# A change to a kernel

A Trainium2 kernel in raw Bass. Each change is traced through the code before it is run; then its result is given, and at the end why.

## The inputs

From the reference program:

~~~python
D_MODEL = 2048
BATCH = 1
SEQ = 256
DEPTH = 2
HEAD_DIM = 128
D_MIX = D_MODEL
A_VDIM = 2 * HEAD_DIM
A_HEADS = (D_MIX // 2) // A_VDIM
B_HEADS = (D_MIX // 4) // HEAD_DIM
C_HEADS = (D_MIX // 4) // HEAD_DIM
IDX_HEADS = 16
IDX_DIM = 128
D_FF = 4 * D_MODEL
N_BUCKETS = 32
MAX_DISTANCE = 128
N_BIAS_HEADS = A_HEADS + C_HEADS
TOPK_CAP = 256
Q_BLOCK = 128
ALPHA = (2 * DEPTH) ** 0.25
INIT_BETA = (8 * DEPTH) ** -0.25
LN_EPS = 1e-5
RMS_EPS = 1e-5
NEG_INF = -1e30
SPLIT_SIZES = [
    A_HEADS * 2 * HEAD_DIM,
    A_HEADS * 2 * HEAD_DIM,
    A_HEADS * A_VDIM,
    B_HEADS * HEAD_DIM,
    B_HEADS * HEAD_DIM,
    B_HEADS * HEAD_DIM,
    C_HEADS * HEAD_DIM,
    C_HEADS * HEAD_DIM,
    C_HEADS * HEAD_DIM,
    IDX_HEADS * IDX_DIM,
    IDX_DIM,
    IDX_HEADS,
]
N_IN = sum(SPLIT_SIZES)
SPLIT_POINTS = [int(v) for v in np.cumsum(SPLIT_SIZES)[:-1]]
kernel_name = 'hybrid_diff_stickbreak_dsa_deepnorm'
_drawn_inputs = setup_inputs
def setup_inputs(seed: int = 0) -> dict:
    key = jax.random.key(seed)
    ks = jax.random.split(key, 16)
    f32 = jnp.float32
    x = jax.random.normal(ks[0], (BATCH, SEQ, D_MODEL), f32)
    w_in = jax.random.normal(ks[1], (DEPTH, D_MODEL, N_IN), f32) * D_MODEL ** -0.5
    w_out = jax.random.normal(ks[2], (DEPTH, D_MIX, D_MODEL), f32) * (D_MIX ** -0.5 * INIT_BETA)
    lam_vecs = jax.random.normal(ks[3], (DEPTH, 4, HEAD_DIM), f32) * 0.1
    a_norm_g = 1.0 + 0.02 * jax.random.normal(ks[4], (DEPTH, A_VDIM), f32)
    b_norm_g = 1.0 + 0.02 * jax.random.normal(ks[5], (DEPTH, B_HEADS * HEAD_DIM), f32)
    c_norm_g = 1.0 + 0.02 * jax.random.normal(ks[6], (DEPTH, C_HEADS * HEAD_DIM), f32)
    idx_k_norm_g = 1.0 + 0.02 * jax.random.normal(ks[7], (DEPTH, IDX_DIM), f32)
    idx_k_norm_b = 0.02 * jax.random.normal(ks[8], (DEPTH, IDX_DIM), f32)
    ln1_g = 1.0 + 0.02 * jax.random.normal(ks[9], (DEPTH, D_MODEL), f32)
    ln1_b = 0.02 * jax.random.normal(ks[10], (DEPTH, D_MODEL), f32)
    w_up = jax.random.normal(ks[11], (DEPTH, D_MODEL, D_FF), f32) * D_MODEL ** -0.5
    w_down = jax.random.normal(ks[12], (DEPTH, D_FF, D_MODEL), f32) * (D_FF ** -0.5 * INIT_BETA)
    ln2_g = 1.0 + 0.02 * jax.random.normal(ks[13], (DEPTH, D_MODEL), f32)
    ln2_b = 0.02 * jax.random.normal(ks[14], (DEPTH, D_MODEL), f32)
    rel_bias = 0.2 * jax.random.normal(ks[15], (N_BUCKETS, N_BIAS_HEADS), f32)
    return {'x': x, 'w_in': w_in, 'w_out': w_out, 'lam_vecs': lam_vecs,
            'a_norm_g': a_norm_g, 'b_norm_g': b_norm_g, 'c_norm_g': c_norm_g,
            'idx_k_norm_g': idx_k_norm_g, 'idx_k_norm_b': idx_k_norm_b,
            'ln1_g': ln1_g, 'ln1_b': ln1_b, 'w_up': w_up, 'w_down': w_down,
            'ln2_g': ln2_g, 'ln2_b': ln2_b, 'rel_bias': rel_bias}
def setup_inputs(seed=0):
    import zlib
    import numpy as np
    out = dict(_drawn_inputs(seed))
    spreads = {}
    factors = {'a_norm_g': 7.092, 'b_norm_g': 7.67, 'c_norm_g': 6.163, 'idx_k_norm_b': 2.836}
    for name, (base, spread) in spreads.items():
        noise = np.random.default_rng([zlib.crc32(name.encode()), seed]).standard_normal(out[name].shape)
        drawn = base * np.exp(spread * noise) if base else spread * noise
        out[name] = __import__('jax').numpy.asarray(drawn.astype(out[name].dtype))
    for name, factor in factors.items():
        out[name] = (out[name] * factor).astype(out[name].dtype)
    return out
~~~

## The kernel

This version passes the check below. Parts that the changes do not touch are left out, as marked.

~~~python
import math
from contextlib import ExitStack
import concourse.bass as bass
import numpy as np
from concourse import mybir
F32 = mybir.dt.float32
F32R = mybir.dt.float32r
ALU = mybir.AluOpType
ACT = mybir.ActivationFunctionType
AX_X = mybir.AxisListType.X
P = 128
LN_EPS = 1e-5
# ... lines 13 to 15 left out
N_BUCKETS = 32
# ... lines 17 to 19 left out
COLS = 512
PAIR = 2
RING = 4
WARM = 9
WARM_FIRST = 4
AHEAD = 2
def bucket_of(dist):
    half = N_BUCKETS // 2
# ... lines 28 to 32 left out
def build(nc, x, w_in, w_out, lam_vecs, a_norm_g, b_norm_g, c_norm_g, idx_k_norm_g, idx_k_norm_b,
          ln1_g, ln1_b, w_up, w_down, ln2_g, ln2_b, rel_bias, out):
    _, SEQ, D = x.shape
    DEPTH, _, N_IN = w_in.shape
    D_FF = w_up.shape[2]
# ... lines 38 to 43 left out
    ALPHA = (2 * DEPTH) ** 0.25
    LAM_INIT = [0.8 - 0.6 * math.exp(-0.3 * layer) for layer in range(DEPTH)]
    KT = D // P
    UNITS = KT // PAIR
    TT = SEQ // P
    HC = COLS // P
    LOAD = 4
    LOADS = KT // LOAD
# ... lines 52 to 57 left out
    IDX_CHUNKS = IDX_HEADS // HC
# ... lines 59 to 62 left out
    IKW, IDX0 = 1, 2
# ... lines 64 to 73 left out
    N_OUT = D // COLS
    OUT0 = N_PROJ
    MLP0 = OUT0 + N_OUT
    QUARTERS = D_FF // D
    UPS = D // COLS
    Q_CHUNKS = UPS + N_OUT
    NC = MLP0 + QUARTERS * Q_CHUNKS
# ... lines 81 to 84 left out
    ALL = DEPTH * NC
    KIND, WIDTH = [], []
    for layer in range(DEPTH):
        KIND += [k for k, _, _ in PROJ] + ["token"] * N_OUT
        WIDTH += [w for _, _, w in PROJ] + [COLS] * (NC - N_PROJ)
        for quarter in range(QUARTERS):
            KIND += ["token" if quarter == 0 and j == 0 else "feature" for j in range(UPS)] + ["token"] * N_OUT
    CLOSING = [c % NC in (LAST_OUT, LAST_DOWN) for c in range(ALL)]
    OPENING = [c > 0 and c % NC in (0, MLP0) for c in range(ALL)]
    BANKS, USES, used = [], [], [0] * HC
# ... lines 95 to 102 left out
    FEATS = [sum(k == "feature" for k in KIND[:c]) for c in range(ALL)]
    UPS_BEFORE = [sum(KIND[d] == "feature" and d % NC >= MLP0 for d in range(c)) for c in range(ALL)]
    HID_L = QUARTERS * KT - (HC - TT)
    N_SOFT = (G - 1) * TT
# ... lines 107 to 112 stand in the diff
        return TT * p + t + 1
    def norm_count(n, t, j):
        return 2 * LOADS * n + LOADS * t + j + 1
    def hidden_count(layer, quarter, k):
        n = k + 1 if quarter > 0 else TT if k < HC else TT + k - HC + 1
        return layer * HID_L + (quarter * KT - (HC - TT) if quarter > 0 else 0) + n
    with ExitStack() as ctx:
        def sb(name, shape, dt=F32):
            return ctx.enter_context(nc.sbuf_tensor(name, shape, dt))
        def sem(name):
            return ctx.enter_context(nc.semaphore(name))
        raw = sb("raw", [P, KT, COLS])
        w_hi = sb("w_hi", [P, RING * PAIR, COLS], F32R)
        w_lo = sb("w_lo", [P, RING * PAIR, COLS], F32R)
        act_a = sb("act_a", [P, KT, 2, SEQ], F32R)
        act_b = sb("act_b", [P, KT, 2, SEQ], F32R)
        y = sb("y", [P, TT, D])
        q_t = sb("q_t", [P, HC, SEQ])
        k_t = sb("k_t", [P, HC, SEQ])
        v_r = sb("v_r", [P, TT, COLS])
        half = sb("half", [P, HC, SEQ])
# ... lines 134 to 158 left out
        park = sb("park", [P, 2 * PAIR, COLS], F32R)
# ... lines 160 to 164 left out
        pw = ctx.enter_context(nc.psum_tensor("pw", [P, HC, COLS], F32))
        pa = ctx.enter_context(nc.psum_tensor("pa", [P, HC, COLS], F32))
# ... lines 167 to 172 left out
        rows = work[:, 0:1024].rearrange("p (t n) -> p t n", t=TT)
# ... lines 174 to 181 left out
        lam_products = work[:, 3072:3072 + 2 * HD].rearrange("p (m d) -> p m d", d=HD)
        key_raw = [k_t[:].rearrange("p h t -> p (h t)")[:, 0:LOAD * KW].rearrange("p (k n) -> p k n", n=KW),
                   gains[:, 2 * HD:2 * HD + LOAD * KW].rearrange("p (k n) -> p k n", n=KW),
# ... lines 185 to 190 stand in the diff
        x_landed = [sem(f"x_landed{p}") for p in range(len(PIECES))]
        first_k_landed = sem("first_k_landed")
        first_k_hi = sem("first_k_hi")
        first_k_lo = sem("first_k_lo")
        landed = [sem(f"landed{s}") for s in range(LOADS)]
        key_landed = [sem(f"key_landed{s}") for s in range(LOADS)]
        key_norm_landed = sem("key_norm_landed")
        first_landed = [sem(f"first_landed{u}") for u in range(UNITS)]
        hi_ready = sem("hi_ready")
        lo_ready = sem("lo_ready")
        unit_free = sem("unit_free")
        bank_full = [sem(f"bank_full{b}") for b in range(HC)]
# ... lines 203 to 207 left out
        offset_done = sem("offset_done")
        out_ready = [[sem(f"out_ready{t}_{j}") for j in range(LOADS)] for t in range(TT)]
        xt_ps = sem("xt_ps")
        a_hi = sem("a_hi")
        a_ready = sem("a_ready")
        mix_hi = sem("mix_hi")
        mix_ready = sem("mix_ready")
# ... lines 215 to 220 stand in the diff
        kidx_seed = sem("kidx_seed")
        kidx_ready = sem("kidx_ready")
# ... lines 223 to 261 left out
        dve_step = sem("dve_step")
# ... lines 263 to 265 left out
        class Steps:
            def __init__(self, eng, semaphore):
                self.eng, self.sem, self.n = eng, semaphore, 0
            def did(self, ins):
                ins.then_inc(self.sem, 1)
                self.n += 1
            def wait(self):
                self.eng.wait_ge(self.sem, self.n)
        OPEN_HOME = [("park", 0, None), ("act_b", 0, 1), ("act_b", 1, 3), ("ring", 0, 4), ("ring", 1, 5), ("act_b", 2, 5),
                     ("ring", 2, 6), ("ring", 3, 7)]
        OPEN_IN_SLOT = [u for u, (where, _, _) in enumerate(OPEN_HOME) if where == "ring"]
        def unit_home(c, u, lo):
            if CLOSING[c] and u < RING:
                return act_a[:, LOAD * u + PAIR * lo:LOAD * u + PAIR * (lo + 1)].rearrange("p k a t -> p k (a t)")
            slot = u % RING
            if OPENING[c]:
                where, slot, _ = OPEN_HOME[u]
                if where == "park":
                    return park[:, PAIR * lo:PAIR * (lo + 1)]
                if where == "act_b":
# ... lines 286 to 292 stand in the diff
            return unit_home(c, u, 1)
        def raw_unit(c, u):
# ... lines 295 to 301 stand in the diff
            if CLOSING[c] and u < RING:
                return c - N_OUT, UNITS - 1
            if CLOSING[c]:
                return c - 1, u
            if OPENING[c]:
                v = OPEN_HOME[u][2]
# ... lines 308 to 314 stand in the diff
        def _(sp):
            in_v = w_in.rearrange("l (k p) n -> l p k n", p=P)
            out_v = w_out.rearrange("l (k p) n -> l p k n", p=P)
            up_v = w_up.rearrange("l (k p) (q n) -> l q p k n", p=P, q=QUARTERS)
# ... lines 319 to 330 stand in the diff
                for dst, src in ((g_ik, idx_k_norm_g), (b_ik, idx_k_norm_b)):
                    nc.sync.dma_start(dst, src[layer:layer + 1, :].broadcast_to([P, src.shape[1]])).then_inc(key_norm_landed, 16)
            def load_offsets():
                for layer in range(DEPTH):
                    for i, src in enumerate((ln1_b, ln2_b)):
                        n = 2 * layer + i
                        if n < 2 * DEPTH - 1:
                            nc.sync.dma_start(half[n * KT:(n + 1) * KT, 0, 0:P],
                                              src[layer:layer + 1, :].rearrange("l (k p) -> (l k) p", p=P)).then_inc(b_landed, 16)
# ... lines 340 to 346 stand in the diff
                    .then_inc(lam_landed, 16)
            _, col0, width0 = PROJ[0]
            def load_x(p):
                cols = slice(PIECES[p][0] * P, PIECES[p][1] * P)
                nc.sync.dma_start(y[:, :, cols], x_v[:, :, cols]).then_inc(x_landed[p], 16)
            nc.sync.dma_start(raw[:, 0:1, :], in_v[0, :, 0:1, col0:col0 + width0]).then_inc(first_k_landed, 16)
            load_x(0)
            load_x(1)
            nc.sync.dma_start(raw[:, 1:PAIR, :], in_v[0, :, 1:PAIR, col0:col0 + width0]).then_inc(first_landed[0], 16)
            for u in range(1, UNITS):
                ks = slice(PAIR * u, PAIR * (u + 1))
                nc.sync.dma_start(raw[:, ks, :], in_v[0, :, ks, col0:col0 + width0]).then_inc(first_landed[u], 16)
                if u in (1, 3, 5):
                    load_x(2 + u // 2)
            for layer in range(DEPTH):
# ... lines 362 to 374 left out
                for n in range(N_OUT):
                    for s in range(LOADS):
                        k = MIX_ROWS[s]
                        load(layer * NC + OUT0 + n, s, out_v[layer, :, k:k + LOAD, n * COLS:(n + 1) * COLS])
# ... lines 379 to 387 stand in the diff
            for t in range(TT):
                for j in range(LOADS):
                    cols = slice(j * COLS, (j + 1) * COLS)
                    sp.wait_ge(out_ready[t][j], 1)
                    nc.sync.dma_start(out_x[:, t, cols], y[:, t, cols]).then_inc(stored, 16)
            sp.wait_ge(stored, 16 * LOADS * TT)
        @block.gpsimd
        def _(pool):
            n_step = 0
            def mask(dst, cols, compare, base, mult, step_, fill, init):
                nonlocal n_step
                nc.gpsimd.memset(dst, init).then_inc(pool_step, 1)
# ... lines 400 to 430 left out
            def load_ln(layer, g, b):
                for dst, src in ((ln_g, g), (ln_b, b)):
                    nc.gpsimd.dma_start(dst, src[layer:layer + 1, :].broadcast_to([P, D])).then_inc(ln_landed, 16)
            for layer in range(DEPTH):
                pool.wait_ge(mix_ready, TT * G * (layer + 1))
                load_ln(layer, ln1_g, ln1_b)
                pool.wait_ge(offset_done, TT * LOADS * (2 * layer + 1))
# ... lines 438 to 440 left out
            for j in range(LOADS):
                pool.wait_ge(gained, norm_count(n, 0, j))
                cols = slice(j * COLS, (j + 1) * COLS)
                nc.gpsimd.tensor_tensor(y[:, 0, cols], y[:, 0, cols], ln_b[:, cols], ALU.add).then_inc(out_ready[0][j], 1)
        @block.tensor
        def _(pe):
            def wait_bank(c, b):
                if USES[c][b] > 0:
                    pe.wait_ge(bank_free[b], USES[c][b])
# ... lines 450 to 456 stand in the diff
                    cols = slice(n * P, (n + 1) * P)
                    both = pw[:, b, 0:2 * n_tok].rearrange("p (a t) -> p a t", a=2)
                    for i in range(PAIR):
                        k = PAIR * u + i
# ... lines 461 to 465 left out
                    if u == UNITS - 1:
                        last.then_inc(bank_full[b], 1)
                if u < UNITS - 1:
                    last.then_inc(unit_free, 1)
            def token_k(c, u, t, src, i):
                hi, lo, width, b = unit_hi(c, u), unit_lo(c, u), WIDTH[c], BANKS[c][t]
                k = PAIR * u + i
                x_hi, x_lo = src[:, k, 0, t * P:(t + 1) * P], src[:, k, 1, t * P:(t + 1) * P]
# ... lines 474 to 476 left out
            def token_tile(c, u, t, src):
# ... lines 478 to 480 left out
                for i in range(PAIR):
                    last = token_k(c, u, t, src, i)
                if u == UNITS - 1:
                    last.then_inc(bank_full[b], 1)
# ... lines 485 to 491 stand in the diff
                        wait_bank(c, b)
                    for i in range(PAIR):
                        k = PAIR * u + i
                        both = w_hi[:, u % RING * PAIR + i, 0:2 * KW]
                        nc.tensor.matmul(pw[:, b, 0:2 * KW], act_a[:, k, 0, t * P:(t + 1) * P], both, start=(k == 0), stop=False)
                        last = nc.tensor.matmul(pw[:, b, 0:KW], act_a[:, k, 1, t * P:(t + 1) * P], both[:, 0:KW],
                                                start=False, stop=(k == KT - 1))
                    if u == UNITS - 1:
                        last.then_inc(bank_full[b], 1)
# ... lines 501 to 509 stand in the diff
                if n >= HC:
                    pe.wait_ge(a_ready, n - HC + 1)
# ... lines 512 to 579 left out
            def turn_probs(layer, g):
                heads = HC if KINDS[g] == "C" else 2
                for t in range(TT):
                    if KINDS[g] == "C":
                        pe.wait_ge(exp_done, N_SOFT * layer + TT * g + t + 1)
                        src = (S0, S1)[t]
                    else:
                        pe.wait_ge(diff_ready, TT * (2 * layer + g - 1) + t + 1)
                        src = (pd0, pd1)[t]
# ... lines 589 to 614 left out
            def turn_rows(layer, g):
                for t in range(TT):
                    pe.wait_ge(rows_ready, TT * (G * layer + g) + t + 1)
                    for i in range(HC):
                        last = nc.tensor.transpose(pa[:, 2 + t, i * P:(i + 1) * P], rows[:, t, i * P:(i + 1) * P], ident[:])
                    last.then_inc(ot_ps, 1)
            def close_block(c, e):
# ... lines 622 to 628 stand in the diff
            def open_block(c, e):
# ... lines 630 to 636 stand in the diff
                        if t == 0:
                            if u == 0:
                                turn_x(e, 0, LOADS - 1)
                            if u >= UNITS - 3:
# ... lines 641 to 695 left out
            def mlp(layer):
                for quarter in range(QUARTERS):
                    for j in range(Q_CHUNKS):
                        c = layer * NC + MLP0 + quarter * Q_CHUNKS + j
                        if OPENING[c]:
                            open_block(c, 2 * layer + 1)
                            continue
# ... lines 703 to 709 stand in the diff
                                    turn_hidden(layer, u - 4)
                                continue
                            if j == UPS:
                                pe.wait_ge(b_ready, hidden_count(layer, quarter, PAIR * u + 1))
# ... lines 714 to 728 left out
        def _(act):
            steps = Steps(act, act_step)
            nc.scalar.preload_act_table_set("natural_log_exp_and_others")
            def split_hi(c, u):
                if c == 0:
                    if u > 0:
# ... lines 735 to 745 stand in the diff
                i = 0
# ... lines 747 to 753 stand in the diff
                    act.wait_ge(bank_full[b], USES[c][b] + 1)
                    n_tok = SEQ - FROM[c]
                    nc.scalar.activation(half[:, n, FROM[c]:SEQ], pw[:, b, n_tok:2 * n_tok], ACT.Copy).then_inc(half_copied, 1)
            def hidden_hi(c):
                k0 = HC * ((c % NC - MLP0) % Q_CHUNKS)
                for n in range(HC):
                    act.wait_ge(hid_ready, HC * UPS_BEFORE[c] + n + 1)
                    nc.scalar.activation(act_b[:, k0 + n, 0, :], hidden[:, n, :], ACT.Copy).then_inc(b_hi, 1)
            def turned_hidden_hi(layer, t):
                act.wait_ge(ht_ps, TT * layer + t + 1)
                nc.scalar.activation(act_b[:, 0:HC, 0, t * P:(t + 1) * P], pa[:, t, :].rearrange("p (i t) -> p i t", i=HC),
                                     ACT.Copy).then_inc(b_hi, 1)
            def take_first(p, t):
                act.wait_ge(xt_ps, first_count(p, t))
                k0, k1 = PIECES[p]
                nc.scalar.activation(act_a[:, k0:k1, 0, t * P:(t + 1) * P],
                                     pa[:, (TT * p + t) % HC, 0:(k1 - k0) * P].rearrange("p (i t) -> p i t", i=k1 - k0),
                                     ACT.Copy).then_inc(a_hi, 1)
# ... lines 772 to 790 left out
            def index_relu(layer, i):
                for t in range(TT):
# ... lines 793 to 796 left out
                    lo, hi = (0, 1) if t == 0 else (1, 3)
# ... lines 798 to 825 left out
            def square_sums(layer, g):
                kind = KINDS[g]
                for t in range(TT):
# ... lines 829 to 831 left out
                    for h in range(2 if kind == "A" else 1):
                        w = COLS // 2 if kind == "A" else COLS
                        src = (rows if kind == "C" else pa)[:, t, h * w:(h + 1) * w]
# ... lines 835 to 849 left out
            def centre(n, t, j):
                act.wait_ge(rstd_ready, TT * n + t + 1)
                piece = y[:, t, j * COLS:(j + 1) * COLS]
# ... lines 853 to 941 left out
            def mlp(layer):
                for j in range(QUARTERS * Q_CHUNKS):
                    c = layer * NC + MLP0 + j
                    if OPENING[c]:
                        open_block(c, 2 * layer)
                        continue
# ... lines 948 to 955 stand in the diff
                            copy_halves(c - 1)
                            hidden_hi(c - 1)
# ... lines 958 to 963 left out
        def _(dve):
            steps = Steps(dve, dve_step)
            V = nc.vector
            def did(ins):
                steps.did(ins)
            def split_lo(c, u):
# ... lines 970 to 978 stand in the diff
                for n, b in enumerate(BANKS[c]):
                    dve.wait_ge(half_copied, HC * FEATS[c] + n + 1)
                    V.tensor_tensor(dst[:, n, FROM[c]:SEQ], pw[:, b, 0:SEQ - FROM[c]], half[:, n, FROM[c]:SEQ], ALU.add) \
                        .then_inc(bank_free[b], 1)
            def take_values(c, t):
                b = BANKS[c][t]
                full(c, b)
                V.tensor_copy(v_r[:, t, :], pw[:, b, :]).then_inc(bank_free[b], 1)
            def take_hidden(c):
                k0 = HC * ((c % NC - MLP0) % Q_CHUNKS)
                layer, quarter = c // NC, (c % NC - MLP0) // Q_CHUNKS
                for n, b in enumerate(BANKS[c]):
                    dve.wait_ge(half_copied, HC * FEATS[c] + n + 1)
                    V.tensor_tensor(hidden[:, n, :], pw[:, b, 0:SEQ], half[:, n, :], ALU.add).then_inc(bank_free[b], 1)
                    dve.wait_ge(bank_free[b], USES[c][b] + 1)
                    V.scalar_tensor_tensor(out=hidden[:, n, :], in0=hidden[:, n, :], scalar=0.0, in1=hidden[:, n, :],
                                           op0=ALU.max, op1=ALU.mult).then_inc(hid_ready, 1)
                for n in range(HC):
                    k = k0 + n
                    dve.wait_ge(b_hi, hidden_count(layer, quarter, k))
                    V.tensor_tensor(act_b[:, k, 1, :], hidden[:, n, :], act_b[:, k, 0, :].bitcast(F32), ALU.subtract) \
                        .then_inc(b_ready, 1)
            def take_hidden_rows(c, t):
# ... lines 1002 to 1004 left out
                steps.wait()
                V.tensor_tensor(hidden_rows[:, t, :], hidden_rows[:, t, :], pw[:, b, :], ALU.mult).then_inc(bank_free[b], 1)
                dve.wait_ge(bank_free[b], USES[c][b] + 1)
                dve.sem_inc(rows_relu, 1)
            def turned_hidden_lo(layer, t):
                dve.wait_ge(b_hi, HID_L * layer + t + 1)
# ... lines 1011 to 1017 stand in the diff
                if first:
                    if c >= MLP0:
                        dve.wait_ge(offset_done, TT * LOADS * (c // NC * 2 + (c % NC >= MLP0)))
                    V.scalar_tensor_tensor(out=piece, in0=piece, scalar=ALPHA, in1=pw[:, b, :], op0=ALU.mult, op1=ALU.add) \
                        .then_inc(bank_free[b], 1)
                else:
                    V.tensor_tensor(piece, piece, pw[:, b, :], ALU.add).then_inc(bank_free[b], 1)
                if with_stats:
                    dve.wait_ge(bank_free[b], USES[c][b] + 1)
                    did(V.bn_stats(stats[:, t, n, :], piece))
            def take_first_lo(p, t):
                dve.wait_ge(a_hi, first_count(p, t))
                k0, k1 = PIECES[p]
                V.tensor_tensor(act_a[:, k0:k1, 1, t * P:(t + 1) * P],
                                pa[:, (TT * p + t) % HC, 0:(k1 - k0) * P].rearrange("p (i t) -> p i t", i=k1 - k0),
                                act_a[:, k0:k1, 0, t * P:(t + 1) * P].bitcast(F32), ALU.subtract).then_inc(a_ready, 1)
# ... lines 1034 to 1051 left out
            def residual_offset(n, i):
                t, j = divmod(i, LOADS)
                cols = slice(j * COLS, (j + 1) * COLS)
                dve.wait_ge(gained, norm_count(n, t, j))
                V.tensor_tensor(y[:, t, cols], y[:, t, cols], ln_b[:, cols], ALU.add).then_inc(offset_done, 1)
# ... lines 1057 to 1074 left out
            def gain(n, t, j):
                cols = slice(j * COLS, (j + 1) * COLS)
# ... lines 1077 to 1079 left out
            def last_gain(n, t, j):
                cols = slice(j * COLS, (j + 1) * COLS)
# ... lines 1082 to 1084 left out
            def last_offset(n, t, j):
                cols = slice(j * COLS, (j + 1) * COLS)
# ... lines 1087 to 1158 left out
            def logits(layer, g, t):
# ... lines 1160 to 1162 left out
                first = SEQ - n
# ... lines 1164 to 1200 left out
            def finish_rows(layer, g):
# ... lines 1202 to 1209 left out
                for t in range(TT):
                    parts = 2 if kind == "A" else 1
                    w = COLS // parts
                    for h in range(parts):
                        src = (rows if kind == "C" else pa)[:, t, h * w:(h + 1) * w]
# ... lines 1215 to 1292 left out
            def mixer(layer):
                for lc in range(MLP0):
# ... lines 1295 to 1304 left out
                    for u in range(UNITS):
# ... lines 1306 to 1331 left out
                        at = (lc - IDX0 - IDX_CHUNKS) * UNITS + u - 7
# ... lines 1333 to 1361 left out
            def mlp(layer):
                for j in range(QUARTERS * Q_CHUNKS):
                    c = layer * NC + MLP0 + j
                    if OPENING[c]:
                        open_block(c, 2 * layer)
                        continue
# ... lines 1368 to 1379 stand in the diff
                            if u >= UNITS - TT:
# ... lines 1381 to 1390 stand in the diff
            for layer in range(DEPTH):
                did(V.memset(one_less[:, layer:layer + 1], 1.0 - LAM_INIT[layer]))
                did(V.memset(neg_init[:, layer:layer + 1], -LAM_INIT[layer]))
            steps.wait()
# ... lines 1395 to 1427 left out
~~~

## The check

Each version is built for the chip and then run in the instruction-level simulator with its race detector on. The run must end, and the outputs must be finite and agree with the reference within bounds. A version can fail by a data race, a semaphore race, a deadlock, NaN or inf, wrong values, a read of memory that it has not written, or a refusal by the build. The simulator fills memory that was never written with NaN and refuses most reads of bytes that still belong to an earlier tile.

## Change 1, to the kernel above

~~~diff
--- before.py
+++ after.py
@@ -107,6 +107,22 @@
     PIECES = [(0, PAIR)] + [(PAIR, HC)] + [(HC * j, HC * (j + 1)) for j in range(1, LOADS)]
     TURN_AT = [None, None, 0, 2, 4]
     FIRST_SPLITS = [(0,), (1, 2), (3, 4), (5, 6), (7,)]
+    FIRST = [c % NC >= MLP0 and (c % NC - MLP0) % Q_CHUNKS in (UPS, UPS + 2) and c % NC + 2 < NC for c in range(ALL)]
+    SECOND = [c > 0 and FIRST[c - 1] for c in range(ALL)]
+    PAIR_ROWS = [[2, 0, 3, 1], [8, 9, 10, 11]]
+    SEVEN_SLOTS = (1, 3)
+    PAIR_STEP = HC
+    FIRST_UNITS = [(s, part) for s in range(LOADS) for part in range(4 if s in SEVEN_SLOTS else 2)]
+    NU = [len(FIRST_UNITS) if FIRST[c] else UNITS for c in range(ALL)]
+    BASE = np.cumsum([0] + NU).tolist()
+    FREED = np.cumsum([0] + [NU[c] - (not FIRST[c]) for c in range(ALL)]).tolist()
+    PAIRS_BEFORE = [sum(FIRST[:c]) for c in range(ALL)]
+    def unit_slot(c, u):
+        return FIRST_UNITS[u] if FIRST[c] else (u // PAIR, u % PAIR)
+    def slot_end(c, s):
+        return BASE[c] + sum(unit_slot(c, u)[0] <= s for u in range(NU[c]))
+    def sevens_before(c, s):
+        return len(SEVEN_SLOTS) * PAIRS_BEFORE[c] + SEVEN_SLOTS.index(s)
     def x_count(e, t, j):
         return TT * len(PIECES) + 2 * LOADS * (e - 1) + LOADS * t + j + 1
     def first_count(p, t):
@@ -185,6 +201,13 @@
                    half[:, 1:HC, :].rearrange("p h t -> p (h t)")[:, 0:LOAD * KW].rearrange("p (k n) -> p k n", n=KW),
                    q_t[:, :, ALL_KEYS:ALL_KEYS + KW]]
         b_rows = half[0:(2 * DEPTH - 1) * KT, 0, 0:P]
+        sums_13 = v_r[:]
+        sums_24 = q_t[:].rearrange("p h t -> p (h t)").rearrange("p (i n) -> p i n", n=COLS)
+        early = v_r[:, 0, :].rearrange("p (w t) -> p w t", t=SEQ)
+        forms = q_t[:].rearrange("p h t -> p (h t)").rearrange("p (f w t) -> p f w t", f=4, t=P)
+        forms_hi, forms_lo = [park[:, PAIR * i:PAIR * (i + 1)].rearrange("p a n -> p (a n)").rearrange("p (f w t) -> p f w t", f=4, t=P)
+                              for i in range(2)]
+        part_a, part_b = [half[:, PAIR * i:PAIR * (i + 1), :].rearrange("p h t -> p (h t)") for i in range(2)]
         hidden = k_t
         hidden_rows = v_r
         vec = work[:, 0:3072].rearrange("p (h j) -> p h j", h=N_BIAS)
@@ -215,6 +238,13 @@
         rows_relu = sem("rows_relu")
         ht_ps = sem("ht_ps")
         hid_ready = sem("hid_ready")
+        sums_ready = sem("sums_ready")
+        forms_ready = sem("forms_ready")
+        forms_split = sem("forms_split")
+        forms_lo_ready = sem("forms_lo_ready")
+        seven_full = sem("seven_full")
+        seven_free = sem("seven_free")
+        first_part = sem("first_part")
         b_hi = sem("b_hi")
         b_ready = sem("b_ready")
         kidx_var = sem("kidx_var")
@@ -286,7 +316,8 @@
                     return act_b[:, LOAD * slot + PAIR * lo:LOAD * slot + PAIR * (lo + 1)].rearrange("p k a t -> p k (a t)")
             if c % NC == IKW:
                 return w_hi[:, slot * PAIR:(slot + 1) * PAIR, lo * KW:(lo + 1) * KW]
-            return (w_lo if lo else w_hi)[:, slot * PAIR:(slot + 1) * PAIR, 0:WIDTH[c]]
+            n = 1 if FIRST[c] and unit_slot(c, u)[1] == 3 else PAIR
+            return (w_lo if lo else w_hi)[:, slot * PAIR:slot * PAIR + n, 0:WIDTH[c]]
         def unit_hi(c, u):
             return unit_home(c, u, 0)
         def unit_lo(c, u):
@@ -295,7 +326,11 @@
             if c % NC == IKW:
                 i = PAIR * u % LOAD
                 return key_raw[PAIR * u // LOAD][:, i:i + PAIR, :]
-            return raw[:, PAIR * u:PAIR * (u + 1), 0:WIDTH[c]]
+            s, part = unit_slot(c, u)
+            if FIRST[c] and s in SEVEN_SLOTS:
+                return (raw[:, LOAD * s:LOAD * (s + 1):2, :], sums_13, sums_24, raw[:, LOAD * s + 3:LOAD * (s + 1), :])[part]
+            at = LOAD * s + PAIR * part
+            return raw[:, at:at + PAIR, 0:WIDTH[c]]
         def raw_loads(c):
             return sum(d % NC != IKW for d in range(1, c + 1))
         def before_unit(c, u):
@@ -308,7 +343,7 @@
                 return (c - 1, v) if v is not None else (-1, 0)
             if u >= RING:
                 return c, u - RING
-            return c - 1, OPEN_IN_SLOT[u] if c > 0 and OPENING[c - 1] else u + RING
+            return c - 1, OPEN_IN_SLOT[u] if c > 0 and OPENING[c - 1] else u + NU[c - 1] - RING
         x_v = x.rearrange("o (t p) n -> p (o t) n", p=P)
         block = ctx.enter_context(nc.Block())
         @block.sync
@@ -319,12 +354,15 @@
             down_v = w_down.rearrange("l (q k p) n -> l q p k n", p=P, q=QUARTERS)
             def load(c, s, src):
                 before = c - 2 if c % NC == IKW + 1 else c - 1
-                sp.wait_ge(lo_ready, before * UNITS + LOAD // PAIR * (s + 1))
-                nc.sync.dma_start(raw[:, LOAD * s:LOAD * (s + 1), 0:WIDTH[c]], src).then_inc(landed[s], 16)
+                sp.wait_ge(lo_ready, slot_end(before, s))
+                dst = raw[:, LOAD * s:LOAD * (s + 1), 0:WIDTH[c]]
+                if FIRST[c] or SECOND[c]:
+                    dst = dst.rearrange("p (a b) n -> p a (b n)", a=2)
+                nc.sync.dma_start(dst, src).then_inc(landed[s], 16)
             def load_keys(layer):
                 c = layer * NC + IKW
                 if layer > 0:
-                    sp.wait_ge(unit_free, c * (UNITS - 1) - 2 * (UNITS - 1))
+                    sp.wait_ge(unit_free, FREED[c - 2])
                 for s in range(LOADS):
                     nc.sync.dma_start(key_raw[s], in_v[layer, :, LOAD * s:LOAD * (s + 1), I_K:END]).then_inc(key_landed[s], 16)
             def load_key_norm(layer):
@@ -340,7 +378,7 @@
             def load_gains(layer):
                 if layer > 0:
                     sp.wait_ge(rows_ready, TT * G * layer)
-                sp.wait_ge(lo_ready, (layer * NC + IKW + 1) * UNITS)
+                sp.wait_ge(lo_ready, BASE[layer * NC + IKW + 1])
                 for dst, src in ((g_a, a_norm_g), (g_b, b_norm_g), (g_c, c_norm_g)):
                     nc.sync.dma_start(dst, src[layer:layer + 1, :].broadcast_to([P, src.shape[1]])).then_inc(gains_landed, 16)
                 nc.sync.dma_start(lam_in, lam_vecs.rearrange("l m d -> l (m d)")[layer:layer + 1, :].broadcast_to([P, 4 * HD])) \
@@ -379,9 +417,13 @@
                 for quarter in range(QUARTERS):
                     for j in range(Q_CHUNKS):
                         w, n = (up_v, j) if j < UPS else (down_v, j - UPS)
+                        c = layer * NC + MLP0 + quarter * Q_CHUNKS + j
                         for s in range(LOADS):
-                            load(layer * NC + MLP0 + quarter * Q_CHUNKS + j, s,
-                                 w[layer, quarter, :, LOAD * s:LOAD * (s + 1), n * COLS:(n + 1) * COLS])
+                            rows, cols = slice(LOAD * s, LOAD * (s + 1)), slice(n * COLS, (n + 1) * COLS)
+                            if FIRST[c] or SECOND[c]:
+                                k, n0 = PAIR_ROWS[SECOND[c]][s], n - SECOND[c]
+                                rows, cols = slice(k, k + PAIR_STEP + 1, PAIR_STEP), slice(n0 * COLS, (n0 + 2) * COLS)
+                            load(c, s, w[layer, quarter, :, rows, cols])
                     if quarter == 0 and layer + 1 < DEPTH:
                         load_key_norm(layer + 1)
             out_x = out.rearrange("o (t p) n -> p (o t) n", p=P)
@@ -450,7 +492,7 @@
             def feature_unit(c, u):
                 hi, lo = unit_hi(c, u), unit_lo(c, u)
                 n_tok = SEQ - FROM[c]
-                pe.wait_ge(lo_ready, c * UNITS + u + 1)
+                pe.wait_ge(lo_ready, BASE[c] + u + 1)
                 for n, b in enumerate(BANKS[c]):
                     if u == 0:
                         wait_bank(c, b)
@@ -485,7 +527,7 @@
                 elif t == TT - 1:
                     last.then_inc(unit_free, 1)
             def ikw_unit(c, u):
-                pe.wait_ge(lo_ready, c * UNITS + u + 1)
+                pe.wait_ge(lo_ready, BASE[c] + u + 1)
                 for t in range(TT):
                     b = BANKS[c][t]
                     if u == 0:
@@ -501,9 +543,60 @@
                     elif t == TT - 1:
                         last.then_inc(unit_free, 1)
             def token_unit(c, u, src):
-                pe.wait_ge(lo_ready, c * UNITS + u + 1)
+                pe.wait_ge(lo_ready, BASE[c] + u + 1)
                 for t in range(TT):
                     token_tile(c, u, t, src)
+            def three(out, x_hi, x_lo, hi, lo, start, stop):
+                nc.tensor.matmul(out, x_hi, hi, start=start, stop=False)
+                nc.tensor.matmul(out, x_hi, lo, start=False, stop=False)
+                return nc.tensor.matmul(out, x_lo, hi, start=False, stop=stop)
+            def pair_unit(c, u, layer, quarter):
+                c0 = c - SECOND[c]
+                s, part = unit_slot(c, u)
+                k = PAIR_ROWS[SECOND[c]][s]
+                hi, lo = unit_hi(c, u), unit_lo(c, u)
+                def rows(row, t):
+                    return [act_b[:, row, a, t * P:(t + 1) * P] for a in range(2)]
+                def form(f, w):
+                    return forms_hi[:, f - 1, w, :], forms_lo[:, f - 1, w, :]
+                if FIRST[c] and s in SEVEN_SLOTS:
+                    w = SEVEN_SLOTS.index(s)
+                    start, stop = w == 0, w == len(SEVEN_SLOTS) - 1
+                    pe.wait_ge(b_ready, hidden_count(layer, quarter, k + PAIR_STEP))
+                    if (w, part) == (0, 0) and PAIRS_BEFORE[c] > 0:
+                        pe.wait_ge(seven_free, PAIRS_BEFORE[c])
+                    if (w, part) == (0, 1):
+                        pe.wait_ge(forms_lo_ready, QUARTERS * layer + quarter + 1)
+                    pe.wait_ge(lo_ready, BASE[c] + u + 1)
+                    if part == 0:
+                        three(pa[:, 0, :], *rows(k, 0), hi[:, 0, :], lo[:, 0, :], start, stop)
+                        last = three(pw[:, BANKS[c][0], :], *rows(k + PAIR_STEP, 0), hi[:, 1, :], lo[:, 1, :], False, False)
+                    elif part == 1:
+                        three(pa[:, 1, :], *form(1, w), hi[:, 0, :], lo[:, 0, :], start, stop)
+                        last = three(pa[:, 3, :], *form(3, w), hi[:, 1, :], lo[:, 1, :], start, stop)
+                    elif part == 2:
+                        last = three(pa[:, 2, :], *form(2, w), hi[:, 0, :], lo[:, 0, :], start, stop)
+                        if stop:
+                            last.then_inc(seven_full, 1)
+                        last = three(pw[:, BANKS[c][1], :], *rows(k + PAIR_STEP, 1), hi[:, 1, :], lo[:, 1, :], False, False)
+                    else:
+                        last = three(pw[:, BANKS[c + 1][0], :], *form(4, w), hi[:, 0, :], lo[:, 0, :], False, False)
+                    last.then_inc(unit_free, 1)
+                    return
+                k += PAIR_STEP * part
+                pe.wait_ge(b_ready, hidden_count(layer, quarter, k))
+                pe.wait_ge(lo_ready, BASE[c] + u + 1)
+                closes = SECOND[c] and u == NU[c] - 1
+                for i in range(2):
+                    for t in range(TT):
+                        b = BANKS[c0 + i][t]
+                        if FIRST[c] and u == 0:
+                            wait_bank(c0 + i, b)
+                        last = three(pw[:, b, :], *rows(k, t), hi[:, i, :], lo[:, i, :], FIRST[c] and u == 0, closes)
+                        if closes:
+                            last.then_inc(bank_full[b], 1)
+                if not closes:
+                    last.then_inc(unit_free, 1)
             def turn_first(p, t):
                 pe.wait_ge(x_landed[p], 16)
                 n = TT * p + t
@@ -622,7 +715,7 @@
                 for t in range(TT):
                     for u in range(UNITS):
                         if t == 0:
-                            pe.wait_ge(lo_ready, c * UNITS + u + 1)
+                            pe.wait_ge(lo_ready, BASE[c] + u + 1)
                         token_tile(c, u, t, act_b)
                         if t > 0 and e < 2 * DEPTH and u >= UNITS - 3:
                             turn_x(e, 0, u - (UNITS - 3))
@@ -630,7 +723,7 @@
                 for t in range(TT):
                     for u in range(UNITS):
                         if t == 0:
-                            pe.wait_ge(lo_ready, c * UNITS + u + 1)
+                            pe.wait_ge(lo_ready, BASE[c] + u + 1)
                         if u % 2 == 0:
                             pe.wait_ge(a_ready, x_count(e, t, u // 2))
                         token_tile(c, u, t, act_a)
@@ -703,7 +796,10 @@
                         if CLOSING[c]:
                             close_block(c, 2 * layer + 2)
                             continue
-                        for u in range(UNITS):
+                        for u in range(NU[c]):
+                            if FIRST[c] or SECOND[c]:
+                                pair_unit(c, u, layer, quarter)
+                                continue
                             if j < UPS:
                                 feature_unit(c, u)
                                 if (quarter, j) == (0, 1) and 4 <= u < 4 + TT:
@@ -735,11 +831,14 @@
                         act.wait_ge(first_landed[u], 16)
                 elif u % (LOAD // PAIR) == 0 and c % NC == IKW:
                     act.wait_ge(key_landed[u * PAIR // LOAD], 16 * (c // NC + 1))
-                elif u % (LOAD // PAIR) == 0:
-                    act.wait_ge(landed[u * PAIR // LOAD], 16 * raw_loads(c))
+                elif c % NC != IKW and unit_slot(c, u)[1] == 0:
+                    act.wait_ge(landed[unit_slot(c, u)[0]], 16 * raw_loads(c))
+                s, part = unit_slot(c, u)
+                if FIRST[c] and s in SEVEN_SLOTS and part in (1, 2):
+                    act.wait_ge(sums_ready, 2 * sevens_before(c, s) + part)
                 before, v = before_unit(c, u)
-                if before >= 0 and v < UNITS - 1:
-                    act.wait_ge(unit_free, before * (UNITS - 1) + v + 1)
+                if before >= 0 and (v < NU[before] - 1 or FIRST[before]):
+                    act.wait_ge(unit_free, FREED[before] + v + 1)
                 elif before >= 0:
                     b = BANKS[before][-1]
                     act.wait_ge(bank_full[b], USES[before][b] + 1)
@@ -747,7 +846,7 @@
                 if c == 0 and u == 0:
                     i = 1
                     act.wait_ge(first_landed[0], 16)
-                nc.scalar.activation(unit_hi(c, u)[:, i:PAIR, :], raw_unit(c, u)[:, i:PAIR, :], ACT.Copy) \
+                nc.scalar.activation(unit_hi(c, u)[:, i:, :], raw_unit(c, u)[:, i:, :], ACT.Copy) \
                     .then_inc(hi_ready, 1)
             def copy_halves(c):
                 for n, b in enumerate(BANKS[c]):
@@ -948,8 +1047,14 @@
                     if CLOSING[c]:
                         close_block(c, 2 * layer + 1)
                         continue
-                    for u in range(UNITS):
+                    for u in range(NU[c]):
                         split_hi(c, u)
+                        if (j % Q_CHUNKS, u) == (2, AHEAD + 2):
+                            act.wait_ge(forms_ready, QUARTERS * layer + j // Q_CHUNKS + 1)
+                            nc.scalar.activation(forms_hi, forms, ACT.Copy).then_inc(forms_split, 1)
+                        if SECOND[c] and u == RING:
+                            act.wait_ge(seven_full, PAIRS_BEFORE[c])
+                            nc.scalar.activation(part_a, pa[:, 0, :], ACT.Copy).then_inc(first_part, 1)
                         if j == 1 and u >= UNITS - TT:
                             turned_hidden_hi(layer, u - (UNITS - TT))
                         if u == AHEAD - 1 and KIND[c - 1] == "feature":
@@ -970,9 +1075,61 @@
                 i = 0
                 if c == 0 and u == 0:
                     i = 1
-                dve.wait_ge(hi_ready, c * UNITS + u + 1)
-                V.tensor_tensor(unit_lo(c, u)[:, i:PAIR, :], raw_unit(c, u)[:, i:PAIR, :],
-                                unit_hi(c, u)[:, i:PAIR, :].bitcast(F32), ALU.subtract).then_inc(lo_ready, 1)
+                dve.wait_ge(hi_ready, BASE[c] + u + 1)
+                V.tensor_tensor(unit_lo(c, u)[:, i:, :], raw_unit(c, u)[:, i:, :],
+                                unit_hi(c, u)[:, i:, :].bitcast(F32), ALU.subtract).then_inc(lo_ready, 1)
+            def sum_weights(c, s):
+                dve.wait_ge(landed[s], 16 * raw_loads(c))
+                at = LOAD * s
+                n = 2 * sevens_before(c, s)
+                V.tensor_tensor(sums_13, raw[:, at + 1:at + 4:2, :], raw[:, at:at + 2, :], ALU.subtract).then_inc(sums_ready, 1)
+                dve.wait_ge(sums_ready, n + 1)
+                did(V.tensor_tensor(sums_24[:, 0, :], raw[:, at + 3, :], sums_13[:, 0, :], ALU.subtract))
+                steps.wait()
+                V.tensor_tensor(sums_24[:, 1, :], raw[:, at + 2, :], sums_24[:, 0, :], ALU.subtract).then_inc(sums_ready, 1)
+            def sum_hidden():
+                early_hi, early_lo = act_b[:, 0:2, 0, :].bitcast(F32), act_b[:, 0:2, 1, :].bitcast(F32)
+                late = hidden[:, 0:2, :]
+                did(V.tensor_tensor(early, early_hi, early_lo, ALU.add))
+                steps.wait()
+                did(V.tensor_tensor(forms[:, 0], late[:, :, P:SEQ], early[:, :, P:SEQ], ALU.add))
+                did(V.tensor_tensor(forms[:, 2], early[:, :, 0:P], early[:, :, P:SEQ], ALU.subtract))
+                steps.wait()
+                did(V.tensor_tensor(forms[:, 1], forms[:, 0], early[:, :, 0:P], ALU.subtract))
+                steps.wait()
+                V.tensor_tensor(forms[:, 3], late[:, :, 0:P], forms[:, 1], ALU.subtract).then_inc(forms_ready, 1)
+            def split_forms(layer, quarter):
+                n = QUARTERS * layer + quarter + 1
+                dve.wait_ge(forms_split, n)
+                dve.wait_ge(forms_ready, n)
+                V.tensor_tensor(forms_lo, forms, forms_hi.bitcast(F32), ALU.subtract).then_inc(forms_lo_ready, 1)
+            def add_part(c, n, t, part):
+                piece = y[:, t, n * COLS:(n + 1) * COLS]
+                if c % NC < MLP0 + Q_CHUNKS:
+                    dve.wait_ge(offset_done, TT * LOADS * (c // NC * 2 + 1))
+                    return V.scalar_tensor_tensor(out=piece, in0=piece, scalar=ALPHA, in1=part, op0=ALU.mult, op1=ALU.add)
+                return V.tensor_tensor(piece, piece, part, ALU.add)
+            def take_seven(c, n, step_):
+                if step_ == 0:
+                    dve.wait_ge(seven_full, PAIRS_BEFORE[c])
+                    did(add_part(c, n - 1, 0, pa[:, 0, :]))
+                if step_ == 1:
+                    dve.wait_ge(first_part, PAIRS_BEFORE[c])
+                    did(V.tensor_tensor(part_a, part_a, pa[:, 2, :], ALU.add))
+                    steps.wait()
+                    did(V.tensor_tensor(part_b, part_a, pa[:, 3, :], ALU.add))
+                if step_ == 2:
+                    steps.wait()
+                    did(V.tensor_tensor(part_a, part_a, pa[:, 1, :], ALU.add))
+                    did(add_part(c, n, 1, part_b))
+                    steps.wait()
+                if step_ == 3:
+                    piece = y[:, 1, n * COLS:(n + 1) * COLS]
+                    V.tensor_tensor(piece, piece, pa[:, 1, :], ALU.add).then_inc(seven_free, 1)
+                    did(add_part(c, n, 0, part_a))
+                    did(add_part(c, n - 1, 1, part_b))
+                    steps.wait()
+                    dve.wait_ge(seven_free, PAIRS_BEFORE[c])
             def full(c, b):
                 dve.wait_ge(bank_full[b], USES[c][b] + 1)
             def add_halves(c, dst):
@@ -1011,7 +1168,7 @@
                 V.tensor_tensor(act_b[:, 0:HC, 1, t * P:(t + 1) * P], pa[:, t, :].rearrange("p (i t) -> p i t", i=HC),
                                 act_b[:, 0:HC, 0, t * P:(t + 1) * P].bitcast(F32), ALU.subtract).then_inc(b_ready, 1)
             def add_to_y(c, n, t, with_stats):
-                first = c % NC < MLP0 + Q_CHUNKS
+                first = c % NC < MLP0 + Q_CHUNKS and not (FIRST[c] or SECOND[c])
                 b = BANKS[c][t]
                 full(c, b)
                 piece = y[:, t, n * COLS:(n + 1) * COLS]
@@ -1368,12 +1525,16 @@
                     if CLOSING[c]:
                         close_block(c, 2 * layer + 1)
                         continue
-                    for u in range(UNITS):
+                    for u in range(NU[c]):
                         if (j, u) == (1, 0):
                             take_hidden_rows(c - 1, 0)
+                        if FIRST[c] and unit_slot(c, u) in [(s, 0) for s in SEVEN_SLOTS]:
+                            sum_weights(c, unit_slot(c, u)[0])
                         split_lo(c, u)
-                        if j == 2:
-                            residual_offset(2 * layer, u)
+                        if SECOND[c] and RING <= u < RING + 4:
+                            take_seven(c, j % Q_CHUNKS - UPS, u - RING)
+                        if j in (2, 3) and u % 2 == 0:
+                            residual_offset(2 * layer, LOADS * (j - 2) + u // 2)
                         if j == 1:
                             if u == 1:
                                 take_hidden_rows(c - 1, 1)
@@ -1381,10 +1542,17 @@
                                 turned_hidden_lo(layer, u - (UNITS - TT))
                         elif u == AHEAD - 1 and KIND[c - 1] == "feature":
                             take_hidden(c - 1)
-                        elif u == AHEAD - 1:
+                            if j % Q_CHUNKS == 2:
+                                sum_hidden()
+                        elif u == AHEAD - 1 and not FIRST[c - 1]:
                             n = j % Q_CHUNKS - 1 - UPS if j % Q_CHUNKS else N_OUT - 1
+                            if SECOND[c - 1]:
+                                for t in range(TT):
+                                    add_to_y(c - 2, n - 1, t, j > (QUARTERS - 1) * Q_CHUNKS + UPS)
                             for t in range(TT):
                                 add_to_y(c - 1, n, t, j > (QUARTERS - 1) * Q_CHUNKS + UPS)
+                        if (j % Q_CHUNKS, u) == (2, AHEAD + 2):
+                            split_forms(layer, j // Q_CHUNKS)
             V.memset(ones[:], 1.0).then_inc(ones_set, 1)
             did(V.memset(eps[:], LN_EPS))
             did(V.memset(q_t[:, :, 0:ALL_KEYS], 0.0))
~~~

### Trace

1. Hunks in order.
 - Tables: FIRST, SECOND, NU, BASE, FREED, slot maps.
 - Aliases: sums_13/early on `v_r`, sums_24/forms on `q_t`, forms_hi/lo on `park`, part_a/b on `half`.
 - Seven semaphores.
 - `unit_home`, `raw_unit`, `before_unit`.
 - SP loads and their waits; `load_keys`, `load_gains`; paired weight loads.
 - PE: wait bases, `three`, `pair_unit`, the block and mlp loops.
 - ACT: waits, the forms split, the `pa` bank 0 copy.
 - DVE: `split_lo`, `sum_weights`, `sum_hidden`, `split_forms`, `take_seven`, `add_to_y`, offset schedule.

2. Tables. KT=16, UNITS=8, Q_CHUNKS=8, UPS=4. FIRST holds at j%8 in (4,6). The last quarter has only j=28, since j=30 gives c%NC+2 = NC. FIRST_UNITS has 2+4+2+4 = 12 entries: s0 is u0-1, s1 is u2-5, s2 is u6-7, s3 is u8-11. FREED adds 12 for FIRST and 7 otherwise. `pair_unit` increments `unit_free` 12 times in FIRST and 7 times in SECOND, because `closes` skips u=7. Counts agree.

3. Loads. For s=1, k=0, rows are slice(0,5,4) = 0,4 over 1024 columns. The destination is [P,2,1024], so raw[4..7] = B11, B12, B21, B22. SECOND rows slice(11,16,4) gives 11,15, in bounds. The load wait `slot_end(before, s)` after FIRST is BASE+2, 6, 8, 12, which covers every split of that slot. `sum_weights` reads raw before the slot's splits on DVE, so it is covered too. In `load_keys`, FREED[c-2] equals the old 7(c-2) if every NU is 8.

4. Ring slots. FIRST u=8..11 sit in slots 0..3; SECOND u=0 gets v = 0+12-4 = 8, slot 0. Its wait is FREED[before]+9; FIRST[before] admits v=11 as well. After SECOND, v=7 takes the `bank_full` branch on BANKS[second][-1]; that is the final matmul group (i=1, t=1). The CLOSING chunk's v=7 of j=27 is a feature chunk with NU 8. Correct.

5. Algebra. sums_13 = (B12-B11, B22-B12) = T1, T3. sums_24[0] = B22-T1 = T2; sums_24[1] = B21-T2. forms: S1 = A21+A22, S2 = S1-A11, S3 = A11-A21, S4 = A12-S2.
 - pa0 = A11·B11, pa1 = S1·T1, pa2 = S2·T2, pa3 = S3·T3.
 - pw gets A12·B21 (C11), A22·(B21-T2) (C21), S4·B22 (C12).
 - `take_seven`: C11 += pa0; part_b = pa0+pa2+pa3 goes to C21 and C22; C22 also gets pa1; C12 gets pa0+pa2+pa1.
 This is the correct 2x2 product. Inner rows (0,4) and (1,5) match forms w=0 and w=1.

6. Is ALPHA applied exactly once? In quarter 0, `add_part` touches (n-1,0), (n,1), (n,0), (n-1,1), once each. `add_to_y` has `first` false for pairs. The extra `piece + pa[:,1]` follows the scaled write after `steps.wait()`. Yes. `residual_offset` indices are 0..3 in j=2 and 4..7 in j=3, eight in total, and `add_part` waits for `offset_done`.

7. Stats. At j=30 both chunks 28 and 29 are added with stats, since 30 > 28, for n=0 and 1. At j=8, n=3 and n-1=2. At j=5 and 7 `not FIRST[c - 1]` skips. Each piece is taken once.

8. PSUM flags. FIRST u=0 starts all four pw banks after `wait_bank`; later groups use start False. pa banks start at w=0 and stop at w=1. The groups need BANKS[c] and BANKS[c+1] disjoint; the deciding lines 95-102 are left out.

9. `seven_full` is attached to the third pa2 matmul of w=1; pa0, pa1 and pa3 were issued earlier, and the Trainium skill's TensorE page says matmuls complete in program order. `seven_free` is attached to the last pa read, in step 3. PE waits `seven_free >= PAIRS_BEFORE[c]` before the next pair. PE's first use of pa0/pa1 follows b_ready, which follows the turned hidden reads.

10. Forms aliasing. `sum_hidden` runs at j%8=2, u=1, after `take_hidden` of features 4-7, so `hidden[:, 0:2]` are rows 4,5. Each DVE dependency has `steps.wait()`. ACT waits `forms_ready`; DVE waits `forms_split` before forms_lo. sums_24 overwrites forms only at j=4. Does park still have PE readers from the last quarter? ACT's split_hi(c,4) waits FREED[c]+1, so PE is past chunk c-1. Opening unit 0 of layer 1 has no own wait, but ACT reaches it after the closing block's own splits, where `split_hi` of unit 4 waits `unit_free` for unit 4 of j=30, so PE is past j=28.

11. sums_13 is rewritten at u=8. DVE's split_lo(7) waited hi_ready BASE+8, so ACT read units 3 and 4 already. `sums_ready` values are 2·sevens+1 and +2, matching ACT's parts 1 and 2.

12. half. part_a is written by ACT at SECOND u=4, after DVE's take_hidden at j=4, u=1; the unit_free/lo_ready chain orders it. The next copy_halves at j=9, u=1 needs unit_free of j=8, past DVE's final `steps.wait()` in step 3. `load_keys(1)` writes half and q_t after units of j=30, likewise past all readers.

13. Deadlock? ACT at SECOND u=4 waits `seven_full`, but split_hi(c,4) has already needed unit (c,0) freed, so PE has finished FIRST. DVE step 1 waits `first_part`, which ACT has issued unconditionally by then. PE's j=6, u=0 bank waits are met by DVE's j=6, u=1 `add_to_y`, whose bank_full comes from j=5. No cycle.

14. Do ACT and DVE both touch pa bank 0? ACT: `nc.scalar.activation(part_a, pa[:, 0, :], ...)`; DVE step 0: `add_part(c, n - 1, 0, pa[:, 0, :])`. Both wait only for `seven_full`, and no wait separates them. The Trainium skill's PSUM page says even two reads from different engines collide. In time, ACT copies 512 elements right after split_hi(4), roughly 0.6 µs, while DVE first runs split_lo(4) over 1024 fp32 elements, above 1 µs, also released by hi_ready of unit 4. The copy should be over first. As a data hazard, two reads conflict on nothing; it remains a real exposure if read pairs are checked by order.

15. Legality: DVE operations take at most one PSUM input, matmul operands are F32R, and outputs are 512 fp32, one bank.

16. Weighing: no certain fault appears. The riskiest new access is the unordered pair of reads of `pa[:, 0, :]`; it is read-only, and `split_lo` in front of `take_seven` keeps it apart in time. Values should match, so a pass is expected, with a bank conflict as the main alternative.

Verdict before the run: it passes the check (chance of passing: 70 in 100).

### Result

The version failed with a data race.

~~~text
PsumBankConflict: PSUM bank conflict (core 0): DVE READ(pa) and the earlier Activation READ(pa) both use PSUM bank 4, partitions 0-31, and nothing orders them: the earlier instruction is Activation instruction #423 and engine DVE is only synchronized with Activation instructions through #422.
Prior Instruction I-15896 : ACT Activation wait:S[seven_full]>=1 out=[dt.float32@half_set:[[1024, 128], [1, 512]]] in=[dt.float32@pa_set:[[2048, 128], [1, 512]], 0, 1, 0] func=ActivationFunctionType.Copy  update:S[first_part]++1
Current Instruction I-19651 : DVE TensorScalarPtr wait:S[offset_done]>=8 out=[dt.float32@y_set:[[4096, 128], [1, 512]]] in=[dt.float32@y_set:[[4096, 128], [1, 512]], 1.4142135623730951, dt.float32@pa_set:[[2048, 128], [1, 512]]] op0=AluOpType.mult reverse0=False op1=AluOpType.add reverse1=False apply_transpose=False is_tensor_scalar_addr=False is_scalar_tensor_tensor=True is_tensor_tensor_scan=False negate_second_output=False  update:S[dve_step]++1
~~~

## Trying a fix

Step 14 found this. Bank 4 is `pa[:, 0, :]`; Activation #423 carries `first_part`, but DVE's step 0 awaits only `seven_full`, leaving it synchronized through #422. Step 0 must await the copy; `first_part` signals that, and already implies `seven_full` because the copy waits for it.

~~~diff
--- before.py
+++ after.py
@@ -1112,5 +1112,5 @@
             def take_seven(c, n, step_):
                 if step_ == 0:
-                    dve.wait_ge(seven_full, PAIRS_BEFORE[c])
+                    dve.wait_ge(first_part, PAIRS_BEFORE[c])
                     did(add_part(c, n - 1, 0, pa[:, 0, :]))
                 if step_ == 1:
~~~

DVE's read of bank 4 now follows Activation's copy, which itself follows PE's `seven_full`. Activation issues the copy after `split_hi` of unit 4 and needs nothing from DVE's step 0, so no cycle arises. Counts do not change, and the wait in step 1 merely becomes redundant. The remaining risk is a second fault that the early stop hid, above all in the reuse of `park`, `q_t`, `v_r` and `half`, or in left-out lines. Chance of passing: 82 in 100.

The patched version passed the check.

The run confirms that making DVE's step 0 await `first_part` closes the reported conflict, and no fault hidden behind it showed; the patched version was not run on a chip. The patch cures the fault with only the order that the two reads need.

## Why change 1 failed

The Trainium skill's PSUM page gives the rule: accesses by two engines to one bank and 32-partition quadrant must be ordered, even when both read. On trn2 it measures overlapping ScalarE and VectorE reads raising `PSUM_COLLISION`, mostly with wrong data. Before the change, `turned_hidden_hi` on ACT and `turned_hidden_lo` on DVE, which read the same banks of `pa`, kept it: `turned_hidden_lo` waits on `b_hi`, which ACT's read increments. The new pair had no such wait.

The trace in hindsight. Step 14 failed. It quoted both accesses, found that "no wait separates them" and recalled that read pairs collide, then set this aside with "As a data hazard, two reads conflict on nothing", keeping only the hedge that it "remains a real exposure if read pairs are checked by order". It used estimated durations, roughly 0.6 µs against more than 1 µs, as if they were an order. Step 16 repeated this: "`split_lo` in front of `take_seven` keeps it apart in time". It named a bank conflict as the main alternative, but its "no certain fault appears" was false. The check counts a PSUM bank conflict as a data race, so missing order was enough.

The `hi_ready` that releases `split_lo` is incremented by the split, before the copy, so it cannot cover the copy. Step 14 and the try name `seven_full` as the only wait of DVE's read; in quarter 0 `add_part` also awaits `offset_done`, which the message prints, but DVE itself increments that semaphore, so it does not order the read after ACT's copy.

Step 13 is right that `first_part` makes no cycle; that says nothing of step 0's read, which came before its wait. Steps 2, 5 and 6, on the unit numbers, the 2x2 product and the once-only `ALPHA`, hold.

To carry over. When a change lets two engines access one PSUM bank in the same 32-partition quadrant, look for a completion wait, or a chain of them, that orders one access before the other; neither that both are reads nor an estimated time gap supplies it.
